# A change to a kernel

A Trainium2 kernel in Tile. Each change is traced through the code before it is run; then its result is given, and at the end why.

## The inputs

From the reference program:

~~~python
D_MODEL = 1024
BATCH = 1
SEQ = 1024
DEPTH = 1
DEC_BATCH = 8
DEC_SEQ = 4
PAST_LEN = 8192
PAGE_SIZE = 128
HEAD_DIM = 64
N_HEADS_A = 8
N_KV_A = 2
N_IDX_HEADS = 8
D_IDX = 64
TOPK_MAX = 256
N_HEADS_B = 8
D_A = N_HEADS_A * HEAD_DIM
D_B = N_HEADS_B * HEAD_DIM
D_MIX = D_A + D_B
D_PLE = 256
N_BUCKETS = 32
MAX_DISTANCE = 128
ROPE_BASE = 10000.0
RET_CHUNK = 128
Q_BLOCK = 128
EPS = 1e-6
SPLIT_SIZES = (D_A, N_KV_A * HEAD_DIM, N_KV_A * HEAD_DIM, N_IDX_HEADS * D_IDX, D_IDX, N_IDX_HEADS, D_A, D_B, D_B, D_B, D_B)
D_IN = D_A + 2 * N_KV_A * HEAD_DIM + N_IDX_HEADS * D_IDX + D_IDX + N_IDX_HEADS + D_A + 4 * D_B
kernel_name = 'hymba_dsa_retention_step'
_drawn_inputs = setup_inputs
def setup_inputs(seed: int = 0) -> dict:
    key = jax.random.key(seed)
    ks = jax.random.split(key, 20)
    f32 = jnp.float32
    n_pages = PAST_LEN // PAGE_SIZE
    n_used = DEC_BATCH * n_pages
    n_pool = n_used + max(1, n_used // 4)
    perm = jax.random.permutation(ks[0], n_pool)[:n_used]
    page_table = perm.reshape(DEC_BATCH, n_pages).astype(jnp.int32)
    nrm = lambda k, shape, s: jax.random.normal(k, shape, f32) * s
    return {
        'x_prompt': nrm(ks[1], (BATCH, SEQ, D_MODEL), 1.0),
        'x_sample': nrm(ks[2], (DEC_BATCH, DEC_SEQ, D_MODEL), 1.0),
        'cache_k': nrm(ks[3], (DEPTH, n_pool, PAGE_SIZE, N_KV_A, HEAD_DIM), 1.0),
        'cache_v': nrm(ks[4], (DEPTH, n_pool, PAGE_SIZE, N_KV_A, HEAD_DIM), 1.0),
        'cache_kidx': nrm(ks[5], (DEPTH, n_pool, PAGE_SIZE, D_IDX), 1.0),
        'state_ret': nrm(ks[6], (DEPTH, DEC_BATCH, N_HEADS_B, HEAD_DIM, HEAD_DIM), 0.5),
        'page_table': page_table,
        'p_prompt': nrm(ks[7], (DEPTH, BATCH, SEQ, D_PLE), 1.0),
        'p_sample': nrm(ks[8], (DEPTH, DEC_BATCH, DEC_SEQ, D_PLE), 1.0),
        'rel_bias': nrm(ks[9], (N_BUCKETS, N_HEADS_A), 0.1),
        'w_in': nrm(ks[10], (DEPTH, D_MODEL, D_IN), D_MODEL ** -0.5),
        'w_out': nrm(ks[11], (DEPTH, D_MIX, D_MODEL), D_MIX ** -0.5),
        'g_pre': 1.0 + nrm(ks[12], (DEPTH, D_MODEL), 0.01),
        'g_post': 1.0 + nrm(ks[13], (DEPTH, D_MODEL), 0.01),
        'w_ple_up': nrm(ks[14], (DEPTH, D_PLE, D_MODEL), D_PLE ** -0.5),
        'w_ple_gate': nrm(ks[15], (DEPTH, D_MODEL, D_MODEL), D_MODEL ** -0.5),
    }
def setup_inputs(seed=0):
    import zlib
    import numpy as np
    out = dict(_drawn_inputs(seed))
    spreads = {}
    factors = {'rel_bias': 8.0, 'g_pre': 3.671, 'g_post': 8.0}
    for name, (base, spread) in spreads.items():
        noise = np.random.default_rng([zlib.crc32(name.encode()), seed]).standard_normal(out[name].shape)
        drawn = base * np.exp(spread * noise) if base else spread * noise
        out[name] = __import__('jax').numpy.asarray(drawn.astype(out[name].dtype))
    for name, factor in factors.items():
        out[name] = (out[name] * factor).astype(out[name].dtype)
    return out
~~~

## The kernel

This version passes the check below. Parts that the changes do not touch are left out, as marked.

~~~python
import math
from contextlib import ExitStack
import numpy as np
import concourse.bass as bass
import concourse.tile as tile
from concourse import mybir
from concourse._compat import with_exitstack
F32 = mybir.dt.float32
F32R = mybir.dt.float32r
BF16 = mybir.dt.bfloat16
I32 = mybir.dt.int32
U16 = mybir.dt.uint16
AF = mybir.ActivationFunctionType
ALU = mybir.AluOpType
AX = mybir.AxisListType
PSUM = bass.MemoryType.PSUM
T = 1024
NTB = 8
NS = 32
# ... lines 20 to 24 left out
TOPK = 256
# ... lines 26 to 34 left out
def _const_table():
# ... lines 36 to 50 left out
    put("slots", np.tile(np.arange(256.0), (128, 1)))
# ... lines 52 to 79 left out
    same = (s[:, None] // 4) == (s[None, :] // 4)
# ... lines 81 to 98 left out
    put("group", (p[:, None] % 32 == p[None, :] % 32) * 1.0)
# ... lines 100 to 105 left out
def tile_step(ctx: ExitStack, tc: tile.TileContext, I, O):
# ... lines 107 to 117 left out
    psum_phase(S=2, b=2, t=2)
    dram = ctx.enter_context(tc.tile_pool(name="dram", bufs=1, space=bass.MemoryType.DRAM))
    cp = ctx.enter_context(pool("cp"))
    kept = {}
    def bank(name, tag="b"):
        if tag in kept.get("tags", ()):
            return kept["pool"].tile([128, 512], F32, tag="s", bufs=1, name=name)
        return psum["pool"].tile([128, 512], F32, tag=tag, bufs=psum["bufs"][tag], name=name)
    def pair(name):
        return psum["pool"].tile([128, 1024], F32, tag="S", bufs=psum["bufs"]["S"], name=name)
    cst = cp.tile([128, CW], F32, name="cst")
    def C(name, rows=128):
        o, w = _CW[name]
        return cst[:rows, o:o + w]
    ident = C("ident")
# ... lines 133 to 155 left out
    def make_toep(tz):
# ... lines 157 to 159 left out
        nc.gpsimd.tensor_copy(rb16, rb[:, None, :].to_broadcast([32, 16, 8]))
        onehot = tz.tile([32, 384], F32, name="onehot")
        nc.sync.dma_start(onehot, I["const"][:32, CW:CW + 384])
        pt = bank("ptz", "t")
# ... lines 164 to 166 left out
        nc.sync.dma_start(toep_d.rearrange("(a r) h c -> (r h) a c", a=8),
                          tw[:, None, :].to_broadcast([128, 8, 384]))
# ... lines 169 to 185 left out
    def rstd_of(ss, rows, scale, name, sp):
        v = sp.tile(list(ss.shape), F32, tag="rs_v", bufs=2, name=f"rv_{name}")
        nc.vector.tensor_scalar(v[:rows], ss[:rows], scale, EPS, op0=ALU.mult, op1=ALU.add)
        y = sp.tile(list(ss.shape), F32, tag="rs_y", bufs=2, name=f"ry_{name}")
        z = sp.tile(list(ss.shape), F32, tag="rs_z", bufs=2, name=f"rz_{name}")
# ... lines 191 to 197 left out
    def proj_b(w, c0, m, consume, groups=(0, 1, 2)):
        hi, lo = w[:2]
        for g in groups:
            pt = bank("pb")
# ... lines 202 to 216 left out
    def mm_s(pt, a, w, n, sp, name, kc=KC):
# ... lines 218 to 221 left out
        t = sp.tile([NS, 256], F32, tag="sumh", bufs=1, name=f"sh_{name}")
# ... lines 223 to 238 left out
    lastidx = lp.tile([128, 8], I32, name="lastidx")
    kidx = lp.tile([128, 16], I32, name="kidx")
    tq = lp.tile([128, NS], F32, name="tq")
    nq = lp.tile([128, NS], F32, name="nq")
    oaT = cp.tile([128, 4, NS], F32, name="oaT")
# ... lines 244 to 247 left out
    def load_pt():
        ptp = lp
        pti = ptp.tile([128, 2, 8], I32, name="pti")
# ... lines 251 to 259 left out
        nc.vector.tensor_scalar(lastidx, lf, 128.0, C("prow"), op0=ALU.mult, op1=ALU.add)
        kf = ptp.tile([128, 8], F32, name="kf")
        nc.vector.tensor_scalar(kf, ptf, 2.0, C("half"), op0=ALU.mult, op1=ALU.add)
        for a in range(2):
            nc.vector.tensor_scalar(kidx[:, a * 8:a * 8 + 8], kf, 2.0, float(a), op0=ALU.mult, op1=ALU.add)
        bi = ptp.tile([128, 2, 8], I32, name="bi")
# ... lines 266 to 330 left out
    def use_kv(g, pt, outs, outp, new):
# ... lines 332 to 334 left out
        tp = bank("kvt", "t")
# ... lines 336 to 364 left out
    def units():
        def triple(w, c0, use):
            for g in range(3):
                proj_b(w, c0, 128, use, (g,))
                yield
        w = [load_w("qa0", wcols((QA, 256))), load_w("qa1", wcols((QA + 256, 256)))]
        loads = [("kava", KA), ("ga0", GA), ("ga1", GA + 256), None]
        for i in range(5):
            for a in range(2):
# ... lines 374 to 376 left out
                yield from triple(w[i], a * 128, use)
# ... lines 378 to 386 left out
    with pool("ix", side="right") as ix:
# ... lines 388 to 390 left out
        def use_ki(g, pt):
# ... lines 392 to 397 left out
            for i in range(0, n, 128):
                tb, rows = g * 3 + i // 128, min(128, n - i)
                tp = bank("kt", "t")
# ... lines 401 to 404 left out
        def index_scores(qb, qis, each=None):
# ... lines 406 to 420 left out
            nc.gpsimd.affine_select(sc[:, qb * 128:], sc[:, qb * 128:], pattern=[[-1, 128]],
                                    compare_op=ALU.is_ge, fill=LOW, base=0, channel_multiplier=1)
# ... lines 423 to 436 left out
        def norm_x(i):
# ... lines 438 to 442 left out
            nc.scalar.activation(junk, xt, AF.Square, accum_out=ss[:rows])
# ... lines 444 to 449 left out
                xin[i + 4] = load_x(i + 4)
        warm = ix.tile([128, 1], F32, name="warm")
        nc.vector.memset(warm, 0.0)
        nc.scalar.activation(warm, warm, AF.Sqrt)
        for i in range(2):
            xin[i] = load_x(i)
        nc.sync.dma_start(gpre, I["g_pre"].to_broadcast([128, D]))
        nc.sync.dma_start(cst[:, :128], I["const"][:, :128])
        xin[2] = load_x(2)
        wki = (ix.tile([128, KC, 72], F32R, name="wkih"),
               ix.tile([128, KC, 72], F32R, name="wkil"))
        raw = score[:, :KC * 72].rearrange("p (k c) -> p k c", c=72)
        nc.sync.dma_start(raw, w_in[:, KI:KI + 72].rearrange("(k p) c -> p k c", p=128))
        nc.gpsimd.tensor_copy(wki[0], raw)
        nc.gpsimd.tensor_tensor(wki[1], raw, wki[0].bitcast(F32), op=ALU.subtract)
        wt = [load_w("qi0", wcols((QI, 256)))]
        def project(g):
            proj_b(wki, 0, 72, use_ki, (g,))
            qis = ix.tile([128, 8, 384], F32R, tag="qis", bufs=2, name=f"qis{g}")
            qiss.append(qis)
            for j in range(4):
                yield
                proj_b(wt[j // 2], (j % 2) * 128, 128,
                       lambda g, pt, j=j: (q_stack(qis[:, 2 * j:2 * j + 2, :], 0.125, g, pt),
                                           q_sample_index(j, pt) if g == 2 else None), (g,))
        qiss = []
        for i in range(3, 6):
            xin[i] = load_x(i)
        for i in range(3):
            norm_x(i)
        wt.append(load_w("qi1", wcols((QI + 256, 256))))
        nc.sync.dma_start(cst[:, 128:], I["const"][:, 128:CW])
        todo = list(range(3, 9))
        def early():
            for ch in "nnnppppp|nnnsppp|":
                if ch == 'n' and todo:
                    norm_x(todo.pop(0))
                elif ch == 'p':
                    next(prj[0], None)
                elif ch == '|':
                    for _ in prj.pop(0):
                        pass
                elif ch == 's':
                    index_scores(2, qiss[0])
        prj = [project(0), project(1)]
        early()
        while prj:
            for _ in prj.pop(0):
                pass
        while todo:
            norm_x(todo.pop(0))
        load_pt()
        make_toep(ix)
        last = project(2)
        pace = [0.0]
        def more():
            pace[0] += 0.2
            while pace[0] >= 1:
                pace[0] -= 1
                next(last, None)
        for qb in (3, 4, 5):
            index_scores(qb, qiss[1], more)
        for _ in last:
            pass
        nc.sync.dma_start(O["kidx_prompt"][0, 0].rearrange("(b p) d -> p b d", p=128), ktok[:, :8, :64])
        nc.sync.dma_start(O["kidx_sample"].rearrange("o b t d -> (o b t) d"), ktok[:NS, 8, :64])
        unit(0)
        for qb in (6, 7):
            index_scores(qb, qiss[2], lambda: unit(0.7))
    bss_ = ExitStack()
    bs = bss_.enter_context(pool("bs", side="right"))
    x16 = mask
# ... lines 522 to 527 stand in the diff
        u16 = score.bitcast(U16).rearrange("p (n two) -> p n two", two=2)
        cnt = bs.tile([128, NB], F32, name="cnt")
        tb_ = bs.tile([128, NB], I32, name="tbits")
        cand = bs.tile([128, NB], I32, name="cand")
        gb = bs.tile([128, NB], I32, name="gb")
        t16 = bs.tile([128, NB], I32, name="t16")
        need = bs.tile([128, NB], F32, name="need")
        c65 = bs.tile([128, NB], F32, name="c65")
        sg = bs.tile([128, NB], F32, name="sg")
        v = bs.tile([128, NB], F32, name="v")
        cf = bs.tile([128, NB], F32, name="cf")
        ge = bs.tile([128, NB], F32, name="ge")
        V = nc.vector
        def count(src, thr, op, scale=None):
            for j, o, n in lens[::-1]:
                t = thr if isinstance(thr, float) else thr[:, j:j + 1]
                if scale and j >= NB - NA:
                    js = bs.tile([128, 2 * T], BF16, tag="rk", bufs=1, name="js")
                    nc.scalar.activation(js[:, :n], src[:, o:o + n], AF.Sign, bias=t, scale=-scale,
                                         accum_out=cnt[:, j:j + 1])
                    continue
                jk = bs.tile([128, T], BF16, tag="jk", bufs=1, name="jk")
                V.tensor_scalar(jk[:, :n], src[:, o:o + n], t, None, op0=op, op1=ALU.add,
                                accum_out=cnt[:, j:j + 1])
            if scale:
                a = slice(NB - NA, NB)
                V.scalar_tensor_tensor(cnt[:, a], cnt[:, a], -0.5, C("halfn")[:, a], op0=ALU.mult, op1=ALU.add)
        for j, o, n in lens:
            V.tensor_copy(x16[:, o:o + n], s16[:, o:o + n, 1])
        yield
        count(x16, 0.0, ALU.is_ge)
        V.tensor_scalar(tb_, cnt, float(TOPK), -1.0, op0=ALU.is_lt, op1=ALU.mult)
        V.tensor_scalar(c65, cnt, float(TOPK), 65535.0, op0=ALU.is_lt, op1=ALU.mult)
        V.tensor_scalar(sg, cnt, float(TOPK), -2.0, op0=ALU.is_lt, op1=ALU.mult)
        V.tensor_scalar(sg, sg, 1.0, None, op0=ALU.add)
        yield
        V.tensor_scalar(cand, tb_, 1 << 30, None, op0=ALU.bitwise_xor)
        for bit in range(30, 15, -1):
            count(x16, cand.bitcast(F32), ALU.is_ge, 1.0 + 2.0 ** -10)
            V.tensor_scalar(gb, cnt, float(TOPK), float(1 << bit), op0=ALU.is_lt, op1=ALU.mult)
            if bit > 16:
                V.scalar_tensor_tensor(cand, gb, 1 << (bit - 1), cand, op0=ALU.bitwise_xor, op1=ALU.bitwise_xor)
            else:
                V.tensor_tensor(tb_, cand, gb, op=ALU.bitwise_xor)
            yield
        V.tensor_scalar(t16, tb_, 16, 16, op0=ALU.arith_shift_right, op1=ALU.arith_shift_left)
        tf = t16.bitcast(F32)
        count(x16, tf, ALU.is_gt)
        V.tensor_scalar(need, cnt, -1.0, float(TOPK), op0=ALU.mult, op1=ALU.add)
        yield
        for j, o, n in lens:
            jj = slice(j, j + 1)
            lw = bs.tile([128, T], U16, tag="eq", bufs=1, name="lw")
            V.tensor_scalar(lw[:, :n], u16[:, o:o + n, 0], c65[:, jj], sg[:, jj],
                            op0=ALU.subtract, op1=ALU.mult)
# ... lines 583 to 597 stand in the diff
        for j, o, n in lens:
            jj = slice(j, j + 1)
            sc = score[:, o:o + n]
            gt = bs.tile([128, T], BF16, tag="jk", bufs=1, name="gt")
            eq = bs.tile([128, T], BF16, tag="eq", bufs=1, name="eq")
            rk = bs.tile([128, T], F32, tag="rk", bufs=1, name="rk")
            V.tensor_scalar(gt[:, :n], sc, tf[:, jj], None, op0=ALU.is_gt, op1=ALU.add,
                            accum_out=cnt[:, jj])
            V.tensor_scalar(need[:, jj], cnt[:, jj], -1.0, float(TOPK), op0=ALU.mult, op1=ALU.add)
            V.tensor_scalar(eq[:, :n], sc, tf[:, jj], None, op0=ALU.is_equal)
            V.tensor_tensor_scan(rk[:, :n], eq[:, :n], eq[:, :n], 0.0, op0=ALU.add, op1=ALU.bypass)
            V.scalar_tensor_tensor(eq[:, :n], rk[:, :n], need[:, jj], eq[:, :n], op0=ALU.is_le, op1=ALU.mult)
# ... lines 610 to 615 stand in the diff
            next(gen, None)
    sx = sxs.enter_context(pool("sx", side="right"))
    wcol = sx.tile([128, 8], F32, name="wcol")
    wst = sx.tile([128, 8, 32], F32, name="wst")
    nc.sync.dma_start(wi_d, wi[:NS, 8, :])
    for a in range(4):
        nc.sync.dma_start(wcol[32 * a:32 * a + 32], bass.AP(tensor=wi_d.tensor, offset=wi_d.offset,
                                                            ap=[[1, 32], [32, 8]]))
    nc.vector.tensor_tensor(wst, wcol[:, :, None].to_broadcast([128, 8, 32]),
                            C("wsel")[:, None, :].to_broadcast([128, 8, 32]), op=ALU.mult)
    pn = bank("pn", "t")
    for h in range(8):
        nc.tensor.matmul(pn[:NS, h * 32:h * 32 + 32], qsn[:, h, :], kis, start=True, stop=True)
    rn = sx.tile([NS, 8, NS], F32, name="rn")
    nc.scalar.activation(rn, pn[:NS, :256].rearrange("p (h k) -> p h k", h=8), AF.Relu)
    nc.vector.tensor_tensor(rn, rn, wi[:NS, 8, :][:, :, None].to_broadcast([NS, 8, NS]), op=ALU.mult)
    nc.vector.tensor_reduce(newsc, rn.rearrange("p h k -> p k h"), axis=AX.X, op=ALU.add)
    nc.vector.tensor_tensor(newsc, newsc, C("nvalid", 32), op=ALU.mult)
    nc.vector.tensor_tensor(newsc, newsc, C("nfill", 32), op=ALU.add)
    pages = I["cache_kidx"][0].rearrange("n (a r) d -> (n a) (r d)", a=4)
    pend = []
    def head_sum(b, rls):
        py = bank("py")
        last_ = nc.tensor.matmul(py[96:128, :], wst[:, b, :], rls[3], start=True, stop=True)
        with tc.issue_after(last_.ins):
            for i in range(3):
                nc.tensor.matmul(py[32 * i:32 * i + 32, :], wst[:, b, :], rls[i], start=True, stop=True)
        ys = sx.tile([128, 512], F32, tag="ys", bufs=2, name="ys")
        nc.scalar.copy(ys, py)
        nc.sync.dma_start(xt_d[b], ys)
        pend.append(lambda: by_key(b, ys))
    def by_key(b, ys):
        pt = bank("pxt", "t")
        for i in range(4):
            nc.tensor.transpose(pt[:, i * 128:(i + 1) * 128], ys[:, i * 128:(i + 1) * 128], ident)
        xe = sx.tile([128, 4, 4, 4, 4], F32, tag="xe", bufs=1, name="xe")
        pv = pt.rearrange("p (r i e) -> p r i e", r=4, i=4)
        for t in range(4):
            nc.vector.tensor_copy(xe[:, t].rearrange("p i r u -> p r i u"), pv[:, :, :, t * 4:t * 4 + 4])
        nc.sync.dma_start(xs_d[:, b * 256:b * 256 + 256], xe.rearrange("p t i r u -> p (t i r u)"))
    def later():
        if pend:
            pend.pop(0)()
    for b in range(8):
        rls = []
        for a in range(2):
            kx = sx.tile([128, 2048], F32, tag="kx", bufs=2, name="kx")
            nc.gpsimd.indirect_dma_start(
                out=kx, out_offset=None, in_=pages,
                in_offset=bass.IndirectOffsetOnAxis(ap=kidx[:, a * 8 + b:a * 8 + b + 1], axis=0))
            for up in range(2):
                pt = pair("ptx")
                kT = sx.tile([128, 1024], F32, tag="kT", bufs=2, name="kT")
                for u2 in range(2):
                    for i in range(4):
                        r2 = up * 8 + i * 2 + u2
                        c0 = u2 * 512 + i * 128
                        nc.tensor.transpose(pt[:, c0:c0 + 128], kx[:, r2 * 128:(r2 + 1) * 128], ident)
                nc.scalar.copy(kT, pt)
                po = bank("pox", "t")
                for u2 in range(2):
                    nc.tensor.matmul(po[u2 * 64:u2 * 64 + 64, :], qbd[:, b, :], kT[:, u2 * 512:u2 * 512 + 512],
                                     start=True, stop=True)
                rl = sx.tile([128, 512], F32, tag="rl", bufs=6, name="rl")
                nc.scalar.activation(rl, po, AF.Relu)
                rls.append(rl)
            later()
            tickb[0] += 1.5
            while tickb[0] >= 1:
                tickb[0] -= 1
                step(bp)
# ... lines 687 to 693 left out
    NX = 2048 + NS
    stk = ExitStack()
    def bisect_sample():
        V = nc.vector
        ss_ = stk.enter_context(pool("sst", side="right"))
        Xt = ss_.tile([128, NX], F32, name="Xt")
        u16 = ss_.tile([128, NX], U16, name="su16")
        jk = ss_.tile([128, NX], BF16, name="sjk")
        lw = jk.bitcast(U16)
# ... lines 703 to 708 left out
        bits = ss_.tile([128, 2], I32, name="sbits")
        nc.sync.dma_start(jk.bitcast(F32)[:, :128], I["const"][:, CW + 384:CW + 512])
        groupr = ss_.tile([128, 128], F32R, name="groupr")
        nc.gpsimd.tensor_copy(groupr, jk.bitcast(F32)[:, :128])
        group = groupr.bitcast(F32)
        cand, gb = (bits[:, i:i + 1] for i in range(2))
        sm = ss_.tile([128, 11], F32, name="ssm")
        cnt, sg, ng, c65, tu, v, need, te, k1, k2, bias = (sm[:, i:i + 1] for i in range(11))
        sgn = ss_.tile([128, 4], F32R, name="sgn")
        ct = cand.bitcast(F32)
        q1 = slice(0, NS)
        def count(thr, op):
            V.tensor_scalar(jk, Xt, thr, None, op0=op, op1=ALU.add, accum_out=cnt)
            t = bank("stot", "t")[:, 0:1]
            nc.tensor.matmul(t, group, cnt, start=True, stop=True)
            return t
        def signs(src, bias, j):
            with nc.allow_low_precision(reason="whole numbers up to NX"):
                nc.scalar.activation(jk, src, AF.Sign, bias=bias, accum_out=sgn[:, j:j + 1])
        def totals():
            t = bank("stot", "t")[:, 0:4]
            nc.tensor.matmul(t, groupr, sgn, start=True, stop=True)
            return t
        def search(src, k, mid):
            s = float(1 << 14)
            b = None
            V.memset(mid, 2 * s - 0.5)
            pre = ss_.tile([128, 4], F32, tag="pre", bufs=2, name="pre")
            for j in range(2):
                nc.gpsimd.memset(pre[:, j:j + 1], 0.5 - (3 - 2 * j) * s)
            for r in range(8):
                if r:
                    b = pre[:, 2:4]
                    for j in range(2):
                        nc.scalar.activation(b[:, j:j + 1], up, AF.Identity, bias=pre[:, j:j + 1], scale=-2.0 * s)
                        signs(src, b[:, j:j + 1], j)
                    if r < 7:
                        pre = ss_.tile([128, 4], F32, tag="pre", bufs=2, name="pre")
                        for j in range(2):
                            nc.gpsimd.tensor_scalar(pre[:, j:j + 1], b[:, j:j + 1], 0.75 * s * (1 - 2 * j), None,
                                                    op0=ALU.add)
                else:
                    for j in range(2):
                        signs(src, pre[:, j:j + 1], j)
                    p0, pre = pre, ss_.tile([128, 4], F32, tag="pre", bufs=2, name="pre")
                    for j in range(2):
                        nc.gpsimd.tensor_scalar(pre[:, j:j + 1], p0[:, j:j + 1], 0.75 * s * (1 - 2 * j), None,
                                                op0=ALU.add)
                c2 = ss_.tile([128, 5], F32, tag="c2", bufs=2, name="c2")
                part = -float(NX)
                for j, c, w in ((0, 0, 704), (1, 704, 688), (2, 1392, 688)):
                    jv = ss_.tile([128, 704], BF16, tag="jv", bufs=1, name="jv")
                    V.tensor_scalar(jv[:, :w], src[:, c:c + w], mid, None, op0=ALU.is_ge, op1=ALU.add,
                                    accum_out=c2[:, j:j + 1])
                    to = c2[:, 3 + j:4 + j] if j < 2 else sgn[:, 2:3]
                    with nc.allow_low_precision(reason="whole numbers up to NX"):
                        V.tensor_scalar(to, c2[:, j:j + 1], 2.0, part, op0=ALU.mult, op1=ALU.add)
                    part = to
                t = totals()
                st = ss_.tile([128, 4], F32, tag="st4", bufs=2, name="st4")
                up = st[:, 3:4]
                nc.scalar.activation(st[:, 0:3], t[:, 0:3], AF.Sign, bias=k, accum_out=up)
                V.scalar_tensor_tensor(mid, up, s / 2, mid, op0=ALU.mult, op1=ALU.add)
                s /= 4
                yield
        hi16 = Xt.bitcast(U16).rearrange("p (n two) -> p n two", two=2)
        V.memset(sgn.bitcast(F32), 0.0)
        V.memset(k1, float(4 * NX - 2 * TOPK + 1))
        V.tensor_scalar(lw, hi16[:, :, 1], float(1 << 15), float((1 << 15) - 1), op0=ALU.is_ge, op1=ALU.mult)
        V.scalar_tensor_tensor(u16, lw, 1 << 15, hi16[:, :, 1], op0=ALU.bitwise_xor, op1=ALU.bitwise_xor)
        yield
        yield from search(u16, k1, tu)
# ... lines 781 to 787 stand in the diff
        V.tensor_scalar(lw, hi16[:, :, 0], c65, sg, op0=ALU.subtract, op1=ALU.mult)
        V.scalar_tensor_tensor(u16, u16, tu, lw, op0=ALU.is_equal, op1=ALU.mult)
# ... lines 790 to 796 stand in the diff
        V.tensor_scalar(cand, cand, 16, None, op0=ALU.logical_shift_left)
        V.tensor_tensor(cand, cand, gb, op=ALU.bitwise_xor)
        tot = count(ct, ALU.is_gt)
        V.tensor_scalar(need, tot, -1.0, float(TOPK), op0=ALU.mult, op1=ALU.add)
        V.tensor_scalar(jk[:, :2048], Xt[:, :2048], ct, None, op0=ALU.is_equal, op1=ALU.add, accum_out=cnt)
        tot = bank("stot", "t")[:, 0:1]
        nc.tensor.matmul(tot, group, cnt, start=True, stop=True)
        V.tensor_copy(te, tot)
        tf = ct[q1]
        need, te = need[q1], te[q1]
        for src, dst in ((tf, tq), (need, nq)):
            t = bank("tbc", "t")
            nc.tensor.transpose(t[:, :NS], src.to_broadcast([NS, 128]), ident[:NS, :NS])
            V.tensor_copy(dst, t[:, :NS])
        xn = Xt[:NS, 2048:]
        sel, eq, rk = (jk.bitcast(F32)[:NS, i * NS:i * NS + NS] for i in range(3))
        V.tensor_scalar(sel, xn, tf, None, op0=ALU.is_gt)
        V.tensor_scalar(eq, xn, tf, None, op0=ALU.is_equal)
        V.tensor_tensor_scan(rk, eq, eq, te, op0=ALU.add, op1=ALU.bypass)
        V.scalar_tensor_tensor(eq, rk, need, eq, op0=ALU.is_le, op1=ALU.mult)
        V.tensor_tensor(sel, sel, eq, op=ALU.add)
        V.tensor_scalar(sel, sel, -BIG, BIG, op0=ALU.mult, op1=ALU.add)
        nc.sync.dma_start(mnew_d, sel)
        yield
    bss = bisect_sample()
    yb_d = dram.tile([128, 9, 4, 128], F32, name="yb_d")
    cosv = C("cos").rearrange("p (t e) -> p t e", t=9)
    sinv = C("sin").rearrange("p (t e) -> p t e", t=9)
    vsc = C("vsc").rearrange("p (t h) -> p t h", t=9)
    epsn = C("epsn").rearrange("p (t h) -> p t h", t=9)
    gend = C("gend")
    rt_stack = ExitStack()
    rt = rt_stack.enter_context(pool("rt", side="right"))
    sbd = [rt.tile([128, 128], F32, name=f"sbd{i}") for i in range(2)]
    s0 = rt.tile([128, 8, 128], F32, name="s0")
    for t in (*sbd, s0):
        nc.gpsimd.memset(t, 0.0)
    def rope(src, rows, tb, name):
        x = src[:rows, :256].rearrange("p (g j e) -> p g j e", g=4, j=2)
        cb = cosv[:rows, tb, :][:, None, None, :].to_broadcast([rows, 4, 2, 32])
        sb = sinv[:rows, tb, :][:, None, :].to_broadcast([rows, 4, 32])
        t1 = rt.tile([128, 4, 2, 32], F32, tag="rp1", bufs=1, name=f"rp1{name}")
        t2 = rt.tile([128, 4, 2, 32], F32, tag="rp2", bufs=1, name=f"rp2{name}")
        qk = rt.tile([128, 256], F32, tag="qk", bufs=9, name=f"qk{name}")
        nc.vector.tensor_tensor(t1[:rows], x, cb, op=ALU.mult)
        nc.vector.tensor_tensor(t2[:rows, :, 0, :], x[:, :, 1, :], sb, op=ALU.mult)
        nc.vector.tensor_tensor(t2[:rows, :, 1, :], x[:, :, 0, :], sb, op=ALU.mult)
        q4 = qk[:rows].rearrange("p (g j e) -> p g j e", g=4, j=2)
        nc.gpsimd.tensor_tensor(q4[:, :, 0, :], t1[:rows, :, 0, :], t2[:rows, :, 0, :], op=ALU.subtract)
        nc.gpsimd.tensor_tensor(q4[:, :, 1, :], t1[:rows, :, 1, :], t2[:rows, :, 1, :], op=ALU.add)
        return qk
    def take_vg(src, rows, tb, hp, name):
        vv = rt.tile([128, 2, 64], F32, tag="vv", bufs=3, name=f"vv{name}")
        sg = rt.tile([128, 128], F32, tag="sg", bufs=10, name=f"sg{name}")
        for j in range(2):
            nc.scalar.activation(vv[:rows, j, :], src[:rows, j * 64:j * 64 + 64], AF.Copy,
                                 scale=vsc[:rows, tb, 2 * hp + j:2 * hp + j + 1])
        nc.scalar.activation(sg[:rows], src[:rows, 128:256], AF.Silu)
        return vv.rearrange("p h v -> p (h v)"), sg
    def chunk_mm(qk, vv, tb, rows, mask_ap, hp):
        r = bank("ret", "c")
        nc.tensor.transpose(r[:, 0:rows], qk[:rows, 0:128], ident[:rows, :rows])
        nc.tensor.transpose(r[:, 128:128 + rows], qk[:rows, 128:256], ident[:rows, :rows])
        qkT = rt.tile([128, 256], F32, tag="qkT", bufs=2, name="qkT")
        rv = r[:, :256].rearrange("p (a r) -> p a r", a=2)[:, :, :rows]
        qv = qkT.rearrange("p (a r) -> p a r", a=2)[:, :, :rows]
        nc.scalar.copy(qv, rv)
        e = second[:, (tb % 4) * 128:(tb % 4) * 128 + 128]
        sm = rt.tile([128, 2, 128], F32, tag="sm", bufs=2, name="sm")
        for j, sc in enumerate((r[:rows, 256:256 + rows], e[:rows, :rows])):
            js = slice(j * 64, j * 64 + 64)
            nc.tensor.matmul(sc, qkT[js, 128:128 + rows], qkT[js, 0:rows], start=True, stop=True)
            nc.vector.tensor_tensor(sm[:rows, j, :rows], sc, mask_ap, op=ALU.mult)
        return r, qkT, sm
    def norm_gate(acc, sgs, ntb, rows, tb0, hp):
# ... lines 872 to 891 left out
        for i in range(nh):
            a = acc[:rows, i // 2, (i % 2) * 64:(i % 2) * 64 + 64]
            if i % 4 < 3:
                nc.scalar.activation(a, a, AF.Identity, bias=z_[:, i:i + 1], scale=y_[:, i:i + 1])
# ... lines 896 to 901 left out
    smask = C("smask", 32)
    bmask = C("bmask", 32)
    qmask = C("qmask").rearrange("p (b t) -> p b t", b=8)
    def ret_sample(hp, qk, sh, acc):
# ... lines 906 to 911 left out
        nc.vector.tensor_tensor(qm, qkT[:, None, 0:NS].to_broadcast([128, 8, NS]), qmask, op=ALU.mult)
# ... lines 913 to 921 left out
        d = bank("dst", "c")
        for j in range(2):
            js = slice(j * 64, j * 64 + 64)
            vm = rt.tile([NS, 8, 64], F32, tag="vm", bufs=1, name="vm")
            nc.vector.tensor_tensor(vm, vv[:NS, None, js].to_broadcast([NS, 8, 64]),
                                    bmask[:, :, None].to_broadcast([NS, 8, 64]), op=ALU.mult)
# ... lines 928 to 938 left out
    slots = C("slots")
    slotid = C("slotid")
    low = C("low")
    def gather(dst, idx):
        return nc.gpsimd.indirect_dma_start(out=dst, out_offset=None, in_=kvflat,
                                            in_offset=bass.IndirectOffsetOnAxis(ap=idx, axis=0))
# ... lines 945 to 947 left out
    def sbank(name, tag):
        return bank(name, tag if tag == "s" or tag in psum["bufs"] else "b")
    sel_ = []
    def sample_select():
        V = nc.vector
        p1 = s1.enter_context(pool("s1"))
        idx = p1.tile([128, NS, 2], I32, name="idx")
# ... lines 955 to 960 left out
        X = p2.tile([128, NS, 64], F32, tag="X2", name="X2")
        nc.sync.dma_start(X, xs_d.rearrange("p (q r) -> p q r", r=64))
# ... lines 963 to 969 left out
        V.tensor_copy(wbias[:, 128:].rearrange("p (b t) -> p b t", b=8),
                      wb0[:, 128:][:, None, :].to_broadcast([128, 8, 4]))
        yield
        tqb = tq[:, :, None].to_broadcast([128, NS, 64])
# ... lines 974 to 979 left out
        end, tot, lim, off, tmp = (sm[:, i, :] for i in range(5))
# ... lines 981 to 985 left out
        nc.gpsimd.tensor_copy(slot16, slots)
        V.tensor_tensor(eq, X, tqb, op=ALU.is_equal)
        V.tensor_tensor(sel, X, tqb, op=ALU.is_gt)
        cx = p2.tile([128, NS, 66], F32, tag="X2", name="cx")
        sc = cx[:, :, :64]
        yield
        def prefix(src):
# ... lines 993 to 998 left out
            t = bank("pfx", "t")
# ... lines 1000 to 1003 left out
        V.tensor_tensor(lim, nq, off, op=ALU.subtract)
        V.tensor_tensor(lim, lim, tmp, op=ALU.add)
        yield
        V.tensor_tensor(cx[:, :, :64], sc, lim[:, :, None].to_broadcast([128, NS, 64]), op=ALU.is_le)
        V.tensor_tensor(eq, sc, eq, op=ALU.mult)
        V.tensor_tensor(sel, sel, eq, op=ALU.add)
        nc.sync.dma_start(sel_d.rearrange("p (q r) -> p q r", r=64), sel[126:128])
        yield
        prefix(sel66)
        V.tensor_tensor(lim, off, tmp, op=ALU.subtract)
        V.tensor_tensor(eq, sc, lim[:, :, None].to_broadcast([128, NS, 64]), op=ALU.add)
        for a in range(2):
            V.tensor_copy(eq66[:, :, 64 + a].rearrange("p (b t) -> p b t", t=4),
                          base[:, a, :][:, :, None].to_broadcast([128, 8, 4]))
        yield
        dcx = sel66
        flat = [x.rearrange("p q r -> p (q r)") for x in (eq66, dcx)]
        for c in range(0, NS * 66, 512):
            w = min(512, NS * 66 - c)
            t = bank("pdf", "t")
            nc.tensor.matmul(t[:, :w], dif16, flat[0][:, c:c + w], start=True, stop=True)
            nc.scalar.copy(flat[1][:, c:c + w], t[:, :w])
        yield
        for q3 in range(0, NS, 3):
            nqs = min(3, NS - q3)
            t = bank("psl", "t")
            for i in range(nqs):
                q = q3 + i
                oh = p2.tile([128, 256], BF16, tag="oh", bufs=3, name="oh")
                V.tensor_scalar(oh, slot16, off[:, q:q + 1], None, op0=ALU.is_ge)
# ... lines 1034 to 1038 left out
            V.tensor_tensor(le[:, :nqs], tv[:, :, :, :64],
                            slotid[:, None, :, None].to_broadcast([128, nqs, 2, 64]), op=ALU.is_le)
            row = p2.tile([128, 3, 2], F32, tag="row", bufs=2, name="row")
            lo_ = p2.tile([128, 3, 2, 2], F32, tag="lo", bufs=2, name="lo_")
            V.tensor_copy(lo_[:, :nqs], tv[:, :, :, 64:])
            V.tensor_reduce(row[:, :nqs], le[:, :nqs], axis=AX.X, op=ALU.add)
# ... lines 1045 to 1048 left out
            yield
        for g in range(2):
            gq = slice(16 * g, 16 * g + 16)
            t = bank("pcf", "t")
            t8 = p2.tile([128, 16, 8], F32, tag="t8", bufs=1, name="t8")
            V.tensor_copy(t8, tot[:, gq][:, :, None].to_broadcast([128, 16, 8]))
            nc.tensor.matmul(t[:, :1], t8.rearrange("p q h -> p (q h)"), C("far"), start=True, stop=True)
            cf = p2.tile([128, 1], F32, tag="cf", bufs=1, name="cf")
            V.tensor_copy(cf, t[:, :1])
            V.tensor_scalar(MA[:, g, :256], slots, cf, BIG, op0=ALU.is_ge, op1=ALU.mult)
# ... lines 1059 to 1067 left out
            yield
        s2.close()
    behind = [None]
    def sample_attn():
        V = nc.vector
        W = 384 + NS
        def gathers(p):
            for b in (2 * p, 2 * p + 1):
                for i in range(9):
# ... lines 1077 to 1083 left out
                    yield
        def attend(p):
# ... lines 1086 to 1096 left out
            for j in range(2):
                V.tensor_tensor(qz[:, j], qsb[j][:, None, :].to_broadcast([128, 4, 32]),
                                C("tmask").rearrange("p (u x) -> p u x", u=4), op=ALU.mult)
                for a in range(2):
# ... lines 1101 to 1104 left out
                    yield
# ... lines 1106 to 1109 left out
            yield
# ... lines 1111 to 1119 left out
            yield
            pr = p3.tile([128, W], F32, tag="pr", bufs=1, name="pr")
            ms = p3.tile([128, 4], F32, tag="ms", bufs=1, name="ms")
            V.tensor_tensor_reduce(pr[rr], ls[rr, :W], MA, 1.0, 3.0e38, op0=ALU.add, op1=ALU.min,
                                   accum_out=ms[rr, 0:1])
            nc.scalar.activation(pr[rr], pr[rr], AF.Exp, bias=ms[rr, 0:1], scale=-1.0, accum_out=ms[rr, 1:2])
            V.reciprocal(ms[rr, 2:3], ms[rr, 1:2])
            V.tensor_scalar(pr[rr], pr[rr], ms[rr, 2:3], None, op0=ALU.mult)
            yield
# ... lines 1129 to 1135 left out
            for a in range(2):
                V.tensor_tensor(PT[:, :, a, :].rearrange("p u (b x) -> p u b x", b=2),
                                t[:, a * 64:a * 64 + 64].rearrange("p (b x) -> p b x", b=2)[:, None, :, :]
                                .to_broadcast([128, 4, 2, 32]),
                                C("tmask").rearrange("p (u x) -> p u x", u=4)[:, :, None, :]
                                .to_broadcast([128, 4, 2, 32]), op=ALU.mult)
            nc.scalar.copy(PW, t[:, 128:192])
            V.tensor_copy(PN, t[:NS, 192:256])
            yield
# ... lines 1145 to 1152 left out
            yield
# ... lines 1154 to 1161 left out
            yield
        yield from gathers(0)
        p3 = s3.enter_context(pool("s3"))
        for p in range(4):
            got = gathers(p + 1) if p < 3 else iter(())
            for n, _ in enumerate(got):
                yield
                if n == 3:
                    break
            for _ in attend(p):
                yield
                for _ in range(2):
                    if next(got, got) is None:
                        yield
            for _ in got:
                yield
# ... lines 1178 to 1186 left out
    second = bank("second", "e")
    tri = C("tri")
# ... lines 1189 to 1194 left out
    for hp in range(4):
# ... lines 1196 to 1205 left out
        sh = mm_s(bank("pqk"), xs, wqk, 256, rt, f"qk{hp}")
        wvg = load_w(f"vgb{hp}", wcols((VB + hp * 128, 128), (GB + hp * 128, 128)))
        qks = []
        for tb in range(8):
            pt = bank("pqk")
# ... lines 1211 to 1216 left out
        sh = mm_s(bank("pvg"), xs, wvg, 256, rt, f"vg{hp}")
        if hp < 3:
            wnext = load_w(f"qkb{hp + 1}", wcols((QB + (hp + 1) * 128, 128), (KB + (hp + 1) * 128, 128)))
        for tb in range(8):
            pt = bank("pvg")
# ... lines 1222 to 1273 left out
    at = a1.enter_context(pool("at1", side="right"))
# ... lines 1275 to 1294 left out
    caus = C("caus")
    for qb in range(8):
# ... lines 1297 to 1304 left out
        for kv in range(2):
            near = ap_.tile([128, 4, 256], F32, tag="near", bufs=2, name="near")
            nc.vector.tensor_tensor(near[:, :, 256 - w:], toep[:, 4 * kv:4 * kv + 4, 256 - w:],
                                    mn_src[:, None, :].to_broadcast([128, 4, w]), op=ALU.add)
            sm = ap_.tile([128, 4], F32, tag="sm", bufs=2, name="sm")
            P = []
            for i4 in range(4):
# ... lines 1312 to 1316 left out
                for c in range(0, n, 512):
                    wc = min(512, n - c)
                    s = bank("sa")
# ... lines 1320 to 1322 left out
                    for x0, x1, add in ((c, cut, mask[:, OFF.get(qb, 0) + c:OFF.get(qb, 0) + cut]),
                                        (cut, c + wc, near[:, h - 4 * kv, cut - n + 256:c + wc - n + 256])):
                        if x1 > x0:
                            nc.vector.tensor_tensor_reduce(L[:, x0:x1], s[:, x0 - c:x1 - c], add, 1.0, least,
                                                           op0=ALU.add, op1=ALU.min, accum_out=mn[:, i:i + 1])
                            least, i = mn[:, i:i + 1], i + 1
                behind[0] = nc.scalar.activation(L[:, :n], L[:, :n], AF.Exp, bias=least, scale=-1.0,
                                                 accum_out=sm[:, i4:i4 + 1])
                more(0.4 + n / 1200)
            ob = bank("ob", "o")
            for kb in range(qb + 1):
                tp = bank("ptp", "t")
# ... lines 1335 to 1347 left out
            rb = bank("rb", "t")
            for i4 in range(4):
                o, c2 = i4 // 2, i4 % 2
                nc.tensor.matmul(rb[64 * o:64 * o + 64, c2 * 128:c2 * 128 + 128],
                                 rs[:, i4:i4 + 1].to_broadcast([128, 64]), ident, start=True, stop=True)
# ... lines 1353 to 1374 left out
    def split_T(src, tb, first=None):
        h = mg.tile([128, KC, 128], F32R, tag="yTh", bufs=8, name=f"yTh{tb}")
        l = mg.tile([128, KC, 128], F32R, tag="yTl", bufs=8, name=f"yTl{tb}")
        for a in range(2):
# ... lines 1379 to 1383 left out
            pt = bank("pty", "t")
# ... lines 1385 to 1402 left out
    pt = bank("ptys", "t")
# ... lines 1404 to 1411 left out
    nc.sync.dma_start(gpost, I["g_post"].to_broadcast([128, D]))
    x2sT = mg.tile([128, KC, NS], F32, name="x2sT")
    ssq = mg.tile([128, 9, 4], F32, name="ssq")
    def take_y(tb, cb, src):
        rows = src.shape[0]
        cs = slice(cb * 256, (cb + 1) * 256)
        jk = mg.tile([128, 256], BF16, tag="jk2", bufs=2, name="jk2")
        nc.scalar.activation(jk[:rows], src, AF.Square, accum_out=ssq[:rows, tb, cb:cb + 1])
        nc.vector.tensor_tensor(x2[tb][:rows, cs], src, gpost[:rows, cs], op=ALU.mult)
    def finish_y(tb):
# ... lines 1422 to 1428 left out
        nc.vector.tensor_reduce(ss[:rows], ssq[:rows, tb], axis=AX.X, op=ALU.add)
# ... lines 1430 to 1433 left out
        else:
            for a in range(2):
                pt = bank("ptxs", "t")
# ... lines 1437 to 1457 left out
    for cb in range(4):
        cs = slice(cb * 256, (cb + 1) * 256)
        for tb in (8, *range(8)) if cb else (0, 1, 2, 8, 3, 4, 5, 6, 7):
            pt = bank("po2")
# ... lines 1462 to 1483 left out
    for cb in range(4):
        cur, curu = wg, wu
        cs = slice(cb * 256, (cb + 1) * 256)
        for tb in (8, *range(8)):
            rows = 128 if tb < 8 else NS
            pg, pu = bank("pg"), bank("pu")
# ... lines 1490 to 1515 left out
def _arrays(inputs):
    r = {name: np.ascontiguousarray(inputs[name]) for name in _INS}
    r["cache_kv"] = np.concatenate([inputs[name][0].reshape(-1, 128) for name in ("cache_k", "cache_v")], axis=1)
# ... lines 1519 to 1521 left out
def kernel(**inputs):
    import concourse.bacc as bacc
    from concourse.bass_utils import run_bass_kernel_spmd
    nc = bacc.Bacc("TRN2", target_bir_lowering=False, num_devices=1)
    arrays, I, O = {}, {}, {}
# ... lines 1527 to 1536 left out
~~~

## The check

Each version is built for the chip and then run in the instruction-level simulator with its race detector on. The run must end, and the outputs must be finite and agree with the reference within bounds. A version can fail by a data race, a semaphore race, a deadlock, NaN or inf, wrong values, a read of memory that it has not written, or a refusal by the build. The simulator fills memory that was never written with NaN and refuses most reads of bytes that still belong to an earlier tile. Tile gives a tile its slot at its first write; tiles of one tag take their slots in the order in which the code first writes them, while other ready work may be reordered; a deadlock over slots is found when the kernel is built.

## Change 1, to the kernel above

~~~diff
--- before.py
+++ after.py
@@ -522,6 +522,12 @@
     y16 = mask.bitcast(U16)
     NB = 6
     NA = 2
+    def anywhere(bad, sp, name):
+        t = bank("pfl", "t")
+        nc.tensor.matmul(t[:1, :1], bad, sp_one, start=True, stop=True)
+        fl = sp.tile([1, 1], I32, name=f"fl{name}")
+        nc.vector.tensor_scalar(fl, t[:1, :1], 0.0, None, op0=ALU.is_gt)
+        return nc.vector.value_load(fl)
     def bisect_prompt():
         lens = [(j, OFF[j + 2], (j + 3) * 128) for j in range(NB)]
         s16 = score.bitcast(BF16).rearrange("p (n two) -> p n two", two=2)
@@ -583,15 +589,27 @@
             V.scalar_tensor_tensor(y16[:, o:o + n], x16[:, o:o + n], tf[:, jj], lw[:, :n],
                                    op0=ALU.is_equal, op1=ALU.mult)
             yield
-        V.memset(v, 0.0)
-        V.memset(cf, float(1 << 15))
-        for bit in range(15, -1, -1):
-            count(y16, cf, ALU.is_ge, 1.0 + 2.0 ** -18)
-            V.tensor_tensor(ge, cnt, need, op=ALU.is_ge)
-            V.scalar_tensor_tensor(v, ge, float(1 << bit), v, op0=ALU.mult, op1=ALU.add)
-            if bit:
-                V.tensor_scalar(cf, v, float(1 << (bit - 1)), None, op0=ALU.add)
-            yield
+        top = bs.tile([128, NB, 8], F32, name="top")
+        pick = bs.tile([128, NB, 8], F32, name="pick")
+        for j, o, n in lens[::-1]:
+            V.max(top[:, j], y16[:, o:o + n])
+        V.scalar_tensor_tensor(ge, need, 8.0, top[:, :, 7], op0=ALU.is_gt, op1=ALU.mult)
+        V.tensor_reduce(cf[:, :1], ge, axis=AX.X, op=ALU.max)
+        V.tensor_tensor(pick, C("slots")[:, None, 1:9].to_broadcast([128, NB, 8]),
+                        need[:, :, None].to_broadcast([128, NB, 8]), op=ALU.is_equal)
+        V.tensor_tensor(pick, pick, top, op=ALU.mult)
+        V.tensor_reduce(v, pick, axis=AX.X, op=ALU.add)
+        many = anywhere(cf[:, :1], bs, "p")
+        yield
+        with tc.If(many > 0):
+            V.memset(v, 0.0)
+            V.memset(cf, float(1 << 15))
+            for bit in range(15, -1, -1):
+                count(y16, cf, ALU.is_ge)
+                V.tensor_tensor(ge, cnt, need, op=ALU.is_ge)
+                V.scalar_tensor_tensor(v, ge, float(1 << bit), v, op0=ALU.mult, op1=ALU.add)
+                if bit:
+                    V.tensor_scalar(cf, v, float(1 << (bit - 1)), None, op0=ALU.add)
         V.tensor_copy(gb, v)
         V.tensor_tensor(tb_, tb_, gb, op=ALU.bitwise_xor)
         tf = tb_.bitcast(F32)
@@ -610,6 +628,8 @@
             V.tensor_tensor(gt[:, :n], gt[:, :n], eq[:, :n], op=ALU.add)
             V.tensor_scalar(mask[:, o:o + n], gt[:, :n], -BIG, BIG, op0=ALU.mult, op1=ALU.add)
             yield
+    sp_one = cp.tile([128, 1], F32, name="sp_one")
+    nc.gpsimd.memset(sp_one, 1.0)
     bp = bisect_prompt()
     def step(gen, n=1):
         for _ in range(n):
@@ -781,7 +801,7 @@
         V.tensor_scalar(bias, tu, -1.0, -0.5, op0=ALU.mult, op1=ALU.add)
         signs(u16, bias, 0)
         t = totals()[:, 0:1]
-        V.tensor_scalar(k2, t, float(8 * NX - 2 * TOPK + 1), None, op0=ALU.add)
+        V.tensor_scalar(k2, t, -0.5, float(TOPK - 2 * NX), op0=ALU.mult, op1=ALU.add)
         V.tensor_scalar(ng, tu, float(1 << 15), None, op0=ALU.is_lt)
         V.tensor_scalar(c65, ng, 65535.0, None, op0=ALU.mult)
         V.tensor_scalar(sg, ng, -2.0, 1.0, op0=ALU.mult, op1=ALU.add)
@@ -790,7 +810,41 @@
         V.tensor_scalar(ng, ng, 98303.0, -32768.0, op0=ALU.mult, op1=ALU.add)
         V.scalar_tensor_tensor(tu, tu, sg, ng, op0=ALU.mult, op1=ALU.add)
         yield
-        yield from search(u16, k2, v)
+        top = ss_.tile([128, 8], F32, name="stop8")
+        V.max(top, u16)
+        V.scalar_tensor_tensor(bias, k2, 8.0, top[:, 7:8], op0=ALU.is_gt, op1=ALU.mult)
+        t = bank("stot", "t")
+        for i in range(4):
+            nc.tensor.matmul(t[:, 8 * i:8 * i + 8], group[32 * i:32 * i + 32, :], top[32 * i:32 * i + 32, :],
+                             start=True, stop=True)
+        many = anywhere(bias, ss_, "s")
+        c32 = ss_.tile([128, 32], F32, name="c32")
+        V.tensor_copy(c32, t[:, :32])
+        yield
+        ge = jk.bitcast(F32)[:, :1024].rearrange("p (a b) -> p a b", a=32)
+        cg = ss_.tile([128, 32], F32, name="scg")
+        V.tensor_tensor(ge, c32[:, None, :].to_broadcast([128, 32, 32]),
+                        c32[:, :, None].to_broadcast([128, 32, 32]), op=ALU.is_ge)
+        V.tensor_reduce(cg, ge, axis=AX.X, op=ALU.add)
+        V.scalar_tensor_tensor(cg, cg, k2, c32, op0=ALU.is_ge, op1=ALU.mult)
+        V.tensor_reduce(v, cg, axis=AX.X, op=ALU.max)
+        yield
+        with tc.If(many > 0):
+            c4 = cg[:NS, :4]
+            lim, cf = te, need
+            V.memset(v, 0.0)
+            V.memset(cf, float(1 << 15))
+            for bit in range(15, -1, -1):
+                V.tensor_scalar(jk, u16, cf, None, op0=ALU.is_ge, op1=ALU.add, accum_out=cnt)
+                for i in range(4):
+                    V.tensor_copy(c4[:, i:i + 1], cnt[32 * i:32 * i + 32])
+                V.tensor_reduce(cnt[q1], c4, axis=AX.X, op=ALU.add)
+                for i in range(1, 4):
+                    V.tensor_copy(cnt[32 * i:32 * i + 32], cnt[q1])
+                V.tensor_tensor(lim, cnt, k2, op=ALU.is_ge)
+                V.scalar_tensor_tensor(v, lim, float(1 << bit), v, op0=ALU.mult, op1=ALU.add)
+                if bit:
+                    V.tensor_scalar(cf, v, float(1 << (bit - 1)), None, op0=ALU.add)
         V.scalar_tensor_tensor(v, v, sg, c65, op0=ALU.mult, op1=ALU.add)
         V.tensor_copy(cand, tu)
         V.tensor_copy(gb, v)
~~~

### Trace

1. The diff, hunk by hunk.
- Hunk 1: new helper `anywhere`: a matmul `bad.T @ sp_one` into `t[:1, :1]` of a PSUM tile of tag "t", an `is_gt` into a [1,1] I32 tile, a `value_load` on VectorE.
- Hunk 2: the low-16-bit bisection of `bisect_prompt` becomes a top-8 pick (`top`, `pick`, [128,6,8] F32 in `bs`); the old loop moves into `tc.If(many > 0)` without the `scale` argument.
- Hunk 3: `sp_one` [128,1] F32 in `cp`, memset to 1.0 on GpSimd.
- Hunk 4: `k2` gets a new formula.
- Hunk 5: `search(u16, k2, v)` is replaced by `V.max`, four matmuls into one tag "t" tile, `anywhere`, a 32×32 rank count in `jk`, and a fallback loop in `tc.If`.

2. `sp_one`. Is it written before its first read? The name is bound and the memset traced before `bp = bisect_prompt()`, and the generator body runs only at later `step` calls. The matmul reads the same tile, so Tile orders it after the memset. Shapes: `bad` [128,1] as lhsT and `sp_one` [128,1] give [1,1], matching `t[:1, :1]`. VectorE reads PSUM and writes SBUF, both allowed.

3. The prompt pick. `need = TOPK - count(x16 > tf)`, and `y16` holds the low half where the high half equals `tf`, otherwise 0. `C("slots")` is `arange(256)`, so `[1:9]` is 1..8. For need = 1, `pick` selects `top[:, j, 0]`; for need = 8, `top[:, j, 7]`. This matches the bisection if `V.max` returns eight values in descending order with repeats; the Trainium skill names an eight-comparator Max8 but does not state that order here.

4. need > 8. No slot matches, so v = 0. `ge = (need > 8) * top[:, :, 7]` is nonzero when the eighth value is above 0, which raises `many`. If the eighth value is 0, the need-th is also 0 and v = 0 is right. The operands of the matmul are non-negative, so the sum over partitions is positive exactly when some row is flagged.

5. The prompt `If` body. All instructions are on VectorE, since `scale` is None. `v`, `cf`, `cnt`, `ge` are existing tiles; `v` is written before the block by `tensor_reduce`, so `V.tensor_copy(gb, v)` reads written data on either path. `count` allocates `jk` (tag "jk", bufs=1) inside the block, 6 × 16 = 96 times, each written once and never read, so each slot frees before the next. No `yield` sits inside the block, so no foreign instruction is traced into it. How the block is lowered when the condition register lives on VectorE alone is not shown in the printed lines. The removed ScalarE `js` path served only `cnt`, which the block now writes on VectorE.

6. `k2`. With S = sum of sign(u − tu − 0.5) over four partitions of NX = 2080 elements, S = 2G − 4NX, where G counts elements above `tu`. Then −0.5·S + TOPK − 2NX = −G + 2NX + 256 − 2NX = 256 − G. That is the remaining need, the same on all four partitions of a group. Against the old constant: S + 8NX − 511 = 2G + 4NX − 511, which added to 2c − 4NX gives a positive sign when c + G ≥ 256. The two agree.

7. The four matmuls, as values. `group[p, q] = 1` when p%32 == q%32. For i = 0, lhsT is `group[0:32, :]` [32,128], rhs `top[0:32]` [32,8], out `t[:, 0:8]`: out[m] = top[m%32]. For i = 1, out columns 8:16 hold top[32 + m%32]; for i = 3, columns 24:32 hold top[96 + m%32]. Each has `start=True`, which clears bits but not data, and nothing accumulates, so earlier columns survive. `group` is the F32 view of `groupr`, written by the GpSimd copy earlier. The intended result is correct.

8. The four matmuls, as placement. Do they run in one row tile? The Trainium skill, "TensorE: Matmul & The Clock Gate", states that the row tile position comes from the start partition of `lhsT` and `rhs`, and that K = 32 matmuls sliced at 32i run concurrently, a few ns apart. Here the starts are 0, 32, 64, 96: four distinct row tiles. The output of each spans M = 128 partitions, all four quadrants.

9. Do they share a bank? `t = bank("stot", "t")` is one [128,512] F32 tile: 2048 bytes per partition, one bank. Byte ranges are 0–32, 32–64, 64–96, 96–128 of that bank. The Trainium skill, "PSUM — Partial Sum Buffer", states that different row tiles may not access one bank at the same time and that software must separate them; measured, such writes into one bank × quadrant raise the collision error at 4 or more fp32 columns per matmul. Each writes 8. Disjoint columns give no protection.

10. Does any line separate them? The loop holds only the matmuls, with no wait, no `issue_after`, no intervening reader. Tile gives two TensorE instructions queue order only, and queue order fixes start and end order but leaves row tiles overlapping in time. By contrast, `chunk_mm` uses two row tiles (`js` at 0 and 64) and sends them to separate tiles `r` and `e`. The new loop has no such separation, and it lies outside the `If`, so it executes on every run: a PSUM bank conflict.

11. Slots of tag "t". `t` is still unread when `anywhere` writes "pfl"; `c32` is copied after. VectorE reads "pfl" and then `t`; two slots suffice if the earlier `totals()` tile is released, and its reader `k2` precedes both. The printed phase gives t=2; a later change of bufs would be in lines left out.

12. The rank count. `ge` takes 1024 F32 of `jk`, whose row is 2080 × 2 = 4160 bytes, 1040 F32: in bounds. `lw` aliases it, but its last read is the `u16` update, already traced. `cg[a]` counts candidates ≥ c32[a]; the maximum with count ≥ k2 is the k2-th largest. A partition truncated at eight matters only if k2 > 8 and its eighth value is nonzero, which `bias` flags.

13. The sample `If` body. `c4` reuses `cg`; `te` and `need` serve as scratch and are rewritten after the block. The cross-quadrant copies have one input each; `tensor_tensor(lim, cnt, k2)` has both inputs starting at partition 0. Growth in SBUF is under 1 KiB per partition.

14. Weighing. The values of both new paths trace correctly. A build refusal over the `If` condition or the partition-96 operand is possible but rests on nothing printed. The same-bank writes from four row tiles occur on every schedule, unconditionally. The forecast is a failure by PSUM bank conflict among the four matmuls into "stot".

Verdict before the run: it fails with a data race (chance of passing: 12 in 100).

### Result

The version failed with a data race.

~~~text
PsumBankConflict: PSUM bank conflict (core 0): PE WRITE(stot_4350) and the earlier PE WRITE(stot_4350) both use PSUM bank 0, partitions 0-31, and nothing orders them: the earlier instruction is PE instruction #2065 and engine PE is only synchronized with PE instructions through #2048. PSUM collision: two Tensor Engine matmuls from different row tiles (stationary operands at SBUF partitions 0 and 32, tiling mode 32x128) write the same PSUM bank quadrant (partitions 0-127 and 0-127) without ordering. The PE array runs different row tiles of one tiling mode concurrently; on trn2 this is NRT error 1004 (PSUM_COLLISION) at 4 or more fp32 columns per matmul and silently wrong sums at 1-2 columns.
Prior Instruction I-4351 :  PE Matmult wait:S[DVE_49]>=740 out=[dt.float32@stot_4350_set:[[512, 128], [1, 8]]] in=[dt.float32@stop8_4347_set:[[8, 32], [1, 8]], dt.float32@groupr_3445_set:[[128, 32], [1, 128]]] start_tensor_calc=True stop_tensor_calc=True tile_size=(32, 128) tile_position=(0, 0) 
Current Instruction I-4352 :  PE Matmult out=[dt.float32@stot_4350_set+8:[[512, 128], [1, 8]]] in=[dt.float32@stop8_4347_set+256:[[8, 32], [1, 8]], dt.float32@groupr_3445_set+4096:[[128, 32], [1, 128]]] start_tensor_calc=True stop_tensor_calc=True tile_size=(32, 128) tile_position=(32, 0) 
~~~

## Trying a fix

Steps 8 to 10 found it: PE writes I-4351 and I-4352, row tiles (0, 0) and (32, 0), share `stot_4350` in PSUM bank 0, unordered. A repair can supply one PSUM tile per row tile, each emptied into `c32` before its slot returns. `anywhere` uses all 128 rows.

~~~diff
--- before.py
+++ after.py
@@ -814,11 +814,11 @@
         V.max(top, u16)
         V.scalar_tensor_tensor(bias, k2, 8.0, top[:, 7:8], op0=ALU.is_gt, op1=ALU.mult)
-        t = bank("stot", "t")
+        c32 = ss_.tile([128, 32], F32, name="c32")
         for i in range(4):
-            nc.tensor.matmul(t[:, 8 * i:8 * i + 8], group[32 * i:32 * i + 32, :], top[32 * i:32 * i + 32, :],
+            t = bank("stot", "t")
+            nc.tensor.matmul(t[:, :8], group[32 * i:32 * i + 32, :], top[32 * i:32 * i + 32, :],
                              start=True, stop=True)
+            V.tensor_copy(c32[:, 8 * i:8 * i + 8], t[:, :8])
         many = anywhere(bias, ss_, "s")
-        c32 = ss_.tile([128, 32], F32, name="c32")
-        V.tensor_copy(c32, t[:, :32])
         yield
         ge = jk.bitcast(F32)[:, :1024].rearrange("p (a b) -> p a b", a=32)
~~~

Two live tiles never share a bank, and a matmul that takes a used slot waits for the VectorE copy that read the earlier matmul's result, so no two row tiles meet in one bank. Each tile is written and read before the next, so even one slot of tag "t" would not deadlock. The values in `c32` and the SBUF total stay the same. What remains is a fault in the later `If` block or in the selection that this stop hid; a pass is more likely. Chance of passing: 77 in 100.

The patched version passed the check.

The pass confirms that one PSUM tile per matmul, each copied into `c32`, removes the conflict; the patched version was not run on a chip. The patch cures the fault. In the patched version, four small copies replace one. A single matmul of `group` over all 128 rows should serve as well, with a [128,32] right operand whose columns 8i to 8i+7 hold `top` on rows 32i to 32i+31 and zeros elsewhere.

## Why change 1 failed

The rule stands in the message and on the PSUM page that step 9 names: different row tiles of one tiling mode run concurrently and may not write one bank quadrant unordered, even at disjoint columns. By that page a trn2 chip raises the collision error from 4 fp32 columns upward, so 8 columns would harm a chip too (not run). Before the change, `count` and `totals` summed over `group` or `groupr` with one matmul over all 128 rows, hence no second row tile.

The trace in hindsight. The forecast was right, for the right cause. Steps 8 to 10 decided it, and they hold.

Step 3 rested on an assumed order of `V.max`, step 5 on the unshown lowering of `tc.If`, and step 11 on left-out `bufs` lines. The failing version built and ran as far as the conflict, which settles step 14's doubt about a refusal and shows that no slot deadlock was found.

The patched version keeps `V.max`, `k2` and both `If` blocks, so the path that its run took gives outputs within bounds. Whether the `If` bodies executed is not shown. A body that ran overwrites the `v` picked from `V.max`, and a body that did not run is untested, so step 3's assumed order and the fallback values are not each confirmed.

To carry over. When a change slices `lhsT` and `rhs` so that matmuls land in different row tiles, check whether those matmuls write the same PSUM bank and quadrant with nothing but queue order between them. Disjoint columns and queue order do not separate row tiles of one tiling mode; another bank, another quadrant or a wait for the earlier matmul's completion does.
